# A change to a kernel

A Trainium2 kernel in raw Bass. Each change is traced through the code before it is run; then its result is given, and at the end why.

## The inputs

From the reference program:

~~~python
D_MODEL = 2048
BATCH = 1
SEQ = 256
DEPTH = 2
N_META = 16
N_A = DEPTH // 2
N_B = DEPTH - N_A
HG_KDIM = 128
HG_HEADS = D_MODEL // HG_KDIM
HG_FDIM = HG_HEADS * HG_KDIM
HG_VDIM = D_MODEL // HG_HEADS
CHUNK = 64
FOX_HEADS = 16
FOX_HDIM = D_MODEL // FOX_HEADS
Q_BLOCK = 128
EPS = 1e-6
MASK_VALUE = -1e30
DEPTH_2 = 1
HYENA_WIDTH = 1024
HYENA_ORDER = 2
HYENA_EMB = 33
HYENA_FILTER_HIDDEN = 64
HYENA_FAST_DECAY = 0.3
HYENA_SLOW_DECAY = 1.5
HYENA_TARGET = 1e-2
MLSTM_WIDTH = 1024
MLSTM_HEADS = 4
MLSTM_HEAD_DIM = MLSTM_WIDTH // MLSTM_HEADS
MLSTM_CHUNK = 128
N_MLSTM_GATES = 4 * MLSTM_HEADS
SHORT_CONV = 3
SHORT_CONV_CH = 3 * HYENA_WIDTH + 2 * MLSTM_WIDTH
IN_COLS = SHORT_CONV_CH + 2 * MLSTM_WIDTH + N_MLSTM_GATES + 2 * D_MODEL
FFN_HIDDEN = -(-8 * D_MODEL // (3 * 256)) * 256
RMS_EPS = 1e-6
_drawn_inputs = setup_inputs
def setup_inputs(seed=0):
    out = dict(first_inputs(seed))
    for name, value in second_inputs(seed + 1).items():
        if name != "x":
            out[name + "_2"] = value
    return out
def setup_inputs(seed=0):
    import zlib
    import numpy as np
    out = dict(_drawn_inputs(seed))
    spreads = {}
    factors = {'gamma_lb': 6.844,
     'a_norm': 3.129,
     'a_out_norm': 4.174,
     'kv_norm': 8.0,
     'fox_b_f': 4.451,
     'fox_k_norm': 8.0,
     'b_norm': 8.0,
     'b_q_norm': 8.0,
     'filt_freq1_2': 30.072,
     'filt_freq2_2': 30.968,
     'norm1_w_2': 8.0,
     'w_in_2': 3.483,
     'conv_w_2': 3.466,
     'conv_b_2': 64.0,
     'filt_w1_2': 3.624,
     'filt_b1_2': 4.386,
     'filt_w2_2': 3.616,
     'filt_b2_2': 8.0,
     'filt_w3_2': 3.584,
     'hyena_bias_2': 5.976,
     'mlstm_gate_bias_2': 64.0,
     'w_branch_a_2': 3.52,
     'w_branch_b_2': 64.0,
     'w_out_2': 3.473,
     'norm2_w_2': 64.0,
     'w_gate_up_2': 33.992,
     'w_down_2': 34.008}
    for name, (base, spread) in spreads.items():
        noise = np.random.default_rng([zlib.crc32(name.encode()), seed]).standard_normal(out[name].shape)
        drawn = base * np.exp(spread * noise) if base else spread * noise
        out[name] = jnp.asarray(drawn.astype(out[name].dtype))
    for name, factor in factors.items():
        out[name] = (out[name] * factor).astype(out[name].dtype)
    return out
~~~

## The kernel

This version passes the check below. Parts that the changes do not touch are left out, as marked.

~~~python
from contextlib import ExitStack
import numpy as np
import concourse.bass as bass
from concourse import mybir
F32 = mybir.dt.float32
F32R = mybir.dt.float32r
U32 = mybir.dt.uint32
ALU = mybir.AluOpType
ACT = mybir.ActivationFunctionType
X = mybir.AxisListType.X
P = 128
D = 2048
# ... lines 13 to 15 left out
HEADS = 16
# ... lines 17 to 35 left out
                  ("filt_b1", 1), ("filt_f1", 1), ("filt_b2", 1), ("filt_f2", 1), ("gate_b", 1)):
    COLS[_name] = _n
    _n += _w
NPARAM = _n
TWO_PI_A = 6.28125
TWO_PI_B = float(np.float32(np.round((2 * np.pi - TWO_PI_A) * 2 ** 21) / 2 ** 21))
TWO_PI_C = float(np.float32(2 * np.pi - TWO_PI_A - TWO_PI_B))
ROUND = 1.5 * 2 ** 23
PI_BELOW = 3.1415925
class Product:
    chunks = 0
    uses = [0, 0]
    def __init__(self, pairs, k_chunks, tok0, tokens, x_tile=0):
        self.c0, self.pairs, self.k_chunks = Product.chunks, pairs, k_chunks
        self.tok0, self.tokens, self.x_tile = tok0, tokens, x_tile
        self.use0 = list(Product.uses)
        self.full_rms = False
        Product.chunks += 2 * pairs * k_chunks
        Product.uses = [u + pairs for u in Product.uses]
    def first(self, gg, c):
        return self.c0 + gg * self.k_chunks + c
    def slot(self, gg, c):
        return self.first(gg, c) % RING
    def index(self, p, gg, c):
        return p * (2 * self.k_chunks) + self.first(gg, c)
    def landings(self, p, gg, c):
        return p * (2 * self.k_chunks // RING) + (self.first(gg, c) // RING + 1)
class Mini:
    def __init__(self, tok0, tokens):
        self.c0, self.tok0, self.tokens = Product.chunks, tok0, tokens
        self.use0 = list(Product.uses)
        Product.chunks += 2
        Product.uses = [Product.uses[0] + 1, Product.uses[1]]
class Columns:
    def __init__(self, n_tiles, tok0, tokens, per_tile=2):
        self.c0, self.n_tiles, self.tok0, self.tokens = Product.chunks, n_tiles, tok0, tokens
        self.per_tile = per_tile
        self.use0 = list(Product.uses)
        self.full_rms = False
        Product.chunks += per_tile * n_tiles
    def done(self, tile):
        return self.c0 + self.per_tile * (tile + 1) + RING
class HeadPlan:
    def __init__(self, prologue, fills):
        self.prologue, self.fills = prologue, fills
        used = prologue
        self.prepared, self.closes = [], {}
        ahead = RING
        self.first_preps = range(ahead, used // 2 + RING)
        ahead = self.first_preps.stop
        n_chunks = (prologue + sum(a + b for a, b in fills)) // 2
        for i, (a, b) in enumerate(fills):
            slots = []
            for units in (used, used + a):
                stop = min(units // 2 + RING, n_chunks)
                slots.append(range(ahead, stop))
                ahead = stop
            self.prepared.append(slots)
            used += a + b
            for tile in range(n_chunks // 2):
                if tile not in self.closes and used >= 4 * tile + 4:
                    self.closes[tile] = i
        assert ahead == n_chunks
    def tiles_at(self, i, slot):
        before = self.prologue + sum(a + b for a, b in self.fills[:i])
        lower = 0 if i == 0 and slot == 0 else before if slot else before - self.fills[i - 1][1]
        upper = before + slot * self.fills[i][0]
        return [tile for tile in range(len(self.closes)) if lower < 4 * tile + 4 <= upper]
# ... lines 104 to 110 stand in the diff
    p["a_in"] = Product(6, 8, 0, T)
    p["a_z"] = Columns(HEADS, 0, T)
    p["a_out"] = Product(2, 8, 0, T)
    p["kv"] = Product(4, 8, 0, T)
    p["fl"] = Mini(0, T)
    p["b_in"] = Columns(2 * HEADS, META, SEQ)
    p["b_out"] = Product(2, 8, 0, SEQ)
    p["w2"] = Product(7, 8, 0, SEQ)
    p["gates"] = Mini(0, SEQ)
    p["mg"] = Product(4, 8, 0, SEQ)
    p["br_b"] = Columns(NT, 0, SEQ, 1)
    p["br_a"] = Product(2, 4, 0, SEQ, x_tile=HT)
    p["out2"] = Product(2, 8, 0, SEQ)
    p["gate_up"] = Product(11, 8, 0, SEQ)
    p["down"] = Product(2, 22, 0, SEQ)
    return p
def program(nc, stream, h_in, params, consts, masks_a, mask_fox, mask_ml, dft, windows, z_pos, w1, w2, w3, gain_f, out):
    prod = layout()
    n_chunks = Product.chunks
    assert n_chunks % RING == 0 and tuple(stream.shape) == (n_chunks, P, CHUNK)
    pieces = {"a_in": 4, "a_out": 4, "kv": 4, "b_in": 4, "b_out": 4, "w2": 4, "branches": 4, "out2": 4,
              "gate_up": 4}
    piece0, x_split = {}, {}
    total = 0
    for name, n in pieces.items():
        piece0[name], total = total, total + n
        x_split[name] = total
    with ExitStack() as ctx:
        sems = {}
        def S(name):
            if name not in sems:
                sems[name] = ctx.enter_context(nc.semaphore(name))
            return sems[name]
        def sb(stack, name, shape, dt=F32):
            return stack.enter_context(nc.sbuf_tensor(name, shape, dt))
        raw = [sb(ctx, f"raw{i}", [P, CHUNK]) for i in range(RING)]
        hi = [sb(ctx, f"hi{i}", [P, CHUNK + 4 * STEP], F32R) for i in range(RING)]
        lo = [sb(ctx, f"lo{i}", [P, CHUNK + 4 * STEP], F32R) for i in range(RING)]
        H = sb(ctx, "H", [P, NT, T])
        par = sb(ctx, "par", [P, NPARAM])
        cst = sb(ctx, "cst", [P, 160])
        small = sb(ctx, "small", [P, 2, T])
        eps_t = sb(ctx, "eps_t", [P, 1])
        ident_r = sb(ctx, "ident_r", [P, HEADS], F32R)
        h2_sum = sb(ctx, "h2_sum", [P, SEQ])
        h2_dif = sb(ctx, "h2_dif", [P, SEQ])
        ident = cst[:, 0:128]
        ones = cst[:, 143:144]
        all_ones = ones.to_broadcast([P, P])
        PS = ctx.enter_context(nc.psum_tensor("PS", [P, 8, 512], F32))
        def pc(name, i, rows=slice(0, P)):
            return par[rows, COLS[name] + i:COLS[name] + i + 1]
        b_bank = (0, 1, 5, 6) * 7 + (0, 1, 0, 1)
        def b_roots(batch, n):
            t = (b_N if batch % 2 else BZ)[:, :, :].rearrange("p h t -> p (h t)")
            return t[:, 0:8 * n].rearrange("p (h t) -> p h t", h=8)
        def b_squared(n):
            return (BK, n, T) if n < HEADS else (BQ, n - HEADS, SEQ)
        def one_hot(i):
            return cst[:, 128 + 15 - i:128 + 31 - i]
        def pick(i, rows):
            return cst[0:rows, i:i + 1].to_broadcast([rows, P])
        with ExitStack() as ph:
            sb(ph, "m_pad0", [P, 1072])
            m_VT = sb(ph, "m_VT", [P, 2, MH, 2 * P + 1])
            m_P = [sb(ph, f"m_P{s}", [P, 2, SEQ]) for s in range(2)]
            sb(ph, "m_pad1", [P, 1336])
# ... lines 178 to 292 left out
        for name in ("a_in", "a_out", "kv", "b_in", "b_out", "w2", "out2", "gate_up"):
# ... lines 294 to 312 left out
        def follow(eng, q, chunk, before, parts, mid=lambda: None, at=2, early={}, late={}, ready=0, nth=2):
# ... lines 314 to 400 left out
        def _(act):
# ... lines 402 to 417 left out
            def prep(k):
                act.wait_ge(landed[k % RING], 16 * (k // RING + 1))
                act.wait_ge(chunk_used, k + 1)
                act.activation(halves(hi, k % RING, tokens_of(k)), raw_halves(k % RING), ACT.Copy).then_inc(hi_ready, 1)
            def mini(m):
                for c in range(2):
                    prep(m.c0 + c)
# ... lines 425 to 525 left out
            for k in range(RING):
                if k == RING - 1:
                    tail()
                prep(q.c0 + k)
# ... lines 530 to 533 left out
            for k in A_PLAN.first_preps[:2]:
                prep(q.c0 + k)
            a_exps(1)
            for k in A_PLAN.first_preps[2:]:
                prep(q.c0 + k)
            for i in range(HEADS):
# ... lines 540 to 547 left out
                for k in A_PLAN.prepared[i][0]:
                    prep(q.c0 + k)
                if i == HEADS - 1:
                    for k in range(2):
                        prep(prod["a_out"].c0 + k)
                if i >= 2:
                    a_out_copy(i - 2)
                for k in A_PLAN.prepared[i][1]:
                    prep(q.c0 + k)
# ... lines 557 to 591 left out
                if n >= HEADS and n % 2 == 0:
                    act.wait_ge(S("b_q"), h // 2 + 1)
                if n >= 4:
                    act.wait_ge(S("b_sum"), n - 3)
                act.activation(b_SQ[n % 4][:, 0:w], x[:, h, :], ACT.Square).then_inc(S("b_sq"), 1)
            def b_log(n):
                act.wait_ge(S("b_sum"), n + 1)
                if n == HEADS:
                    act.wait_ge(S("b_kn"), 8)
                if n == HEADS + 8:
                    act.wait_ge(S("b_kn"), HEADS)
                w = b_squared(n)[2]
                act.activation(b_roots(n // 8, w)[:, n % 8, :], PS[:, b_bank[n], 0:w], ACT.Ln, bias=eps_t[:, :],
                               scale=1.0 / P).then_inc(S("b_log"), 1)
                if n % 8 == 7:
                    act.wait_ge(S("b_log"), n + 1)
                    t = b_roots(n // 8, w)
                    act.activation(t, t, ACT.Exp, scale=-0.5).then_inc(S("b_root"), 1)
            b_pieces = [input_piece("b_in", 2, BN, SEQ, k, mini_piece_free("b_in")) for k in range(4)]
            prep(q.c0)
            prep(q.c0 + 1)
            for k in (0, 1):
                b_pieces[k]()
            prep(q.c0 + 2)
            for k in (2, 3):
                b_pieces[k]()
            prep(q.c0 + 3)
            for k in range(2 * HEADS):
                if k < HEADS:
                    b_square(k)
                elif k > HEADS and k < 2 * HEADS - 1:
                    b_square(k - 1)
                if k == 2:
                    b_mid()
                if k in (8, 14):
                    filter_sine(k // 14)
                if 3 <= k < HEADS + 3:
                    b_log(k - 3)
                elif k > HEADS + 3:
                    b_log(k - 4)
                prep(q.c0 + k + 4)
            for n in (2 * HEADS - 2, 2 * HEADS - 1):
                b_square(n)
            for n in (2 * HEADS - 4, 2 * HEADS - 3):
                b_log(n)
            def b_gate(m):
                act.wait_ge(S("b_z"), m + 1)
                act.activation(BZ[:, 2 * m:2 * m + 2, :], BZ[:, 2 * m:2 * m + 2, :], ACT.Silu).then_inc(S("b_act"), 1)
            def b_split(g):
                act.wait_ge(S("b_y"), 4 * g + 4)
                hi_part(x_hi_flat, g, SEQ, BZ[:, 4 * g:4 * g + 4, :])\
                    .then_inc(S("xh_ready"), 1)
            def b_pt_copy(h):
                act.wait_ge(S("b_pt"), h + 1)
                if h >= 2:
                    act.wait_ge(S("b_o"), h - 1)
                act.activation(b_PT[h % 2][:, 0:384], PS[:, 6, 0:384], ACT.Copy).then_inc(S("b_pta"), 1)
            z0 = q.c0 + 2 * HEADS
            for k in B_PLAN.first_preps:
                prep(z0 + k)
            for n in (2 * HEADS - 2, 2 * HEADS - 1):
                b_log(n)
            act.wait_ge(S("b_cleared"), 1)
            for i in range(HEADS):
                s = i % 2
                act.wait_ge(S("b_vt"), i + 1)
                if i >= 2:
# ... lines 659 to 669 stand in the diff
                act.activation(b_L[s][:, 0:144], b_L[s][:, 0:144], ACT.Exp, bias=b_st[:, s, 0, 0:1],
# ... lines 671 to 678 stand in the diff
            def b_first():
                act.wait_ge(chunk_used, prod["b_out"].c0 + RING - 1)
                b_split(0)
            def b_last():
                b_split(1)
                b_pt_copy(HEADS - 1)
                b_gate(HEADS // 2 - 1)
            def b_rest():
                act.wait_ge(chunk_used, prod["b_out"].c0 + RING)
                b_split(2)
            w2_late, w2_early, w2_last = input_pieces("w2", (3, 2), MG, META, SEQ)
            follow(act, prod["b_out"], chunk, lambda: None, [(2, nothing)],
                   early={2: b_first, 3: b_last, 4: b_rest, 6: lambda: b_split(3)}, late=w2_late, ready=2)
            q = prod["w2"]
            def silu_qk(p, gg):
                act.wait_ge(S("conv_step"), p * 24 + (12 * gg + 12))
                dst = QK[:, bass.ds((p - 3) * 8 + 4 * gg, 4), :]
                act.activation(dst, dst, ACT.Silu).then_inc(S("m_qk"), 1)
            tail_w2 = follow(act, q, chunk, w2_last,
                             [(3, nothing), (2, silu_qk), (1, nothing), (1, through(q, MO, 6, ACT.Sigmoid, "m_o"))],
                             lambda: rms(2, SEQ), at=3, early=w2_early, nth=5)
            mini(prod["gates"])
            def gate_rows():
                act.wait_ge(S("m_gates_scaled"), 1)
                for d in range(2):
                    for k in range(2):
                        r = 32 * (2 * d + k)
                        act.activation(MR[:, d, k, :], small[r:r + MH, 0, 0:SEQ], ACT.Identity,
                                       bias=pc("gate_b", 0, slice(r, r + MH))).then_inc(S("m_gates"), 1)
            def gate_logs():
                act.wait_ge(S("m_abs"), 1)
                own(act.activation(MR[:, :, 3, :], MR[:, :, 2, :], ACT.Exp, scale=-1.0))
                act.activation(MR[:, :, 3, :], MR[:, :, 3, :], ACT.Ln, bias=ones[0:MH, 0:1]).then_inc(S("m_ln"), 1)
            q = prod["mg"]
            tail_mg = follow(act, q, chunk, lambda: None, [(4, through(q, MG, 0, ACT.Sigmoid, "merge_gates"))],
                             early={3: tail_w2, 4: gate_rows, 6: gate_logs}, nth=5)
            def mixers():
                def values(b):
                    act.wait_ge(S("m_vt"), b + 1)
                    act.activation(m_VT[:, b // 2, 2 * (b % 2):2 * (b % 2) + 2, 0:2 * P],
                                   PS[:, 4 + b, :].rearrange("p (h v) -> p h v", h=2), ACT.Copy).then_inc(S("m_v"), 1)
                def weights(n):
                    h, d, s = n // 2, n % 2, n % 2
                    act.wait_ge(S("m_arg"), n + 1)
                    if n >= 2:
                        act.wait_ge(S("m_p"), n - 1)
                    for st in range(2):
                        k = 8 * d + 4 * st + h
                        act.activation(m_W[s][:, st, :], m_NM[s][:, st, :], ACT.Exp, bias=m_C[:, k:k + 1])\
                            .then_inc(S("m_w"), 1)
                def forward(h):
                    act.wait_ge(S("m_r"), 2 * h + 1)
                    if h:
                        act.wait_ge(S("m_y"), 2 * h)
                    for tb in range(2):
                        act.activation(m_FW[:, tb, :], PS[:, 4 + tb, 0:2 * P], ACT.Identity, scale=m_R[:, 2 * h, tb:tb + 1])\
                            .then_inc(S("m_fw"), 1)
                act.wait_ge(S("m_ct"), 1)
                act.activation(m_C[:, :], PS[:, 3, 0:16], ACT.Copy).then_inc(S("m_c"), 1)
                act.activation(m_F[:, :], PS[:, 3, 16:32], ACT.Exp).then_inc(S("m_c"), 1)
                act.wait_ge(S("m_c"), 2)
                for n in range(2 * MH + 1):
                    if n < 2 * MH:
                        weights(n)
                    if n < 2:
                        for b in (n, n + 2):
                            values(b)
# ... lines 746 to 765 left out
                def ahead(fs):
                    for f in fs:
                        prep(q.c0 + RING + f)
# ... lines 769 to 794 left out
            for k in range(RING):
                prep(q.c0 + k)
# ... lines 797 to 847 left out
        def _(dve):
# ... lines 849 to 866 left out
            def prep(k):
                dve.wait_ge(hi_ready, k + 1)
                dve.wait_ge(chunk_used, k + 1)
                dve.tensor_tensor(halves(lo, k % RING, tokens_of(k)), raw_halves(k % RING),
                                  halves(hi, k % RING, tokens_of(k)).bitcast(F32), ALU.subtract).then_inc(lo_ready, 1)
            def mini(m):
                for c in range(2):
                    prep(m.c0 + c)
# ... lines 875 to 1056 left out
            def a_gate_out(tile):
                dve.wait_ge(chunk_used, q.done(tile))
# ... lines 1059 to 1074 left out
            for k in range(RING):
                if k == RING - 1:
                    tail()
                prep(q.c0 + k)
# ... lines 1079 to 1082 left out
            for k in A_PLAN.first_preps[:2]:
                prep(q.c0 + k)
            a_diffs(1)
            for k in A_PLAN.first_preps[2:]:
                prep(q.c0 + k)
            for i in range(HEADS):
# ... lines 1089 to 1097 left out
                for k in A_PLAN.prepared[i][0]:
                    prep(q.c0 + k)
                if i == HEADS - 1:
                    for k in range(2):
                        prep(prod["a_out"].c0 + k)
# ... lines 1103 to 1106 left out
                for k in A_PLAN.prepared[i][1]:
                    prep(q.c0 + k)
# ... lines 1109 to 1128 left out
            def b_input():
# ... lines 1130 to 1132 left out
                prep(q.c0 + 2)
                for k in (2, 3):
                    input_piece("b_in", BN, SEQ, k)()
                prep(q.c0 + 3)
# ... lines 1137 to 1158 left out
            def b_pair(dst, m, tile, name):
                dve.wait_ge(chunk_used, q.done(tile + 2 * m + 1))
# ... lines 1161 to 1167 left out
            def b_query_norm(h):
                dve.wait_ge(S("b_root"), h // 8 + 3)
                dve.scalar_tensor_tensor(out=BQ[:, h, :], in0=BQ[:, h, :], scalar=b_gq[:, h:h + 1],
                                         in1=b_roots(h // 8 + 2, SEQ)[:, h % 8, :], op0=ALU.mult, op1=ALU.mult)\
                    .then_inc(S("b_qn"), 1)
            def b_pt_copy(h):
                dve.wait_ge(S("b_pt"), h + 1)
                if h >= 2:
                    dve.wait_ge(S("b_o"), h - 1)
                dve.tensor_copy(b_PT[h % 2][0:16, 384:640], PS[0:16, 7, 0:256]).then_inc(S("b_ptb"), 1)
            def b_logits(h):
                s = h % 2
                dve.wait_ge(S("b_s"), h + 1)
                if h == 0:
                    dve.wait_ge(S("mask_fox_landed"), 16)
                if h >= 2:
                    dve.wait_ge(S("b_pt"), h - 1)
                for i, (a, b) in enumerate(((0, 144), (144, 416))):
                    dve.scalar_tensor_tensor(out=b_L[s][:, a:b], in0=PS[:, 4, a:b],
                                             scalar=b_FQ[:, HEADS * i + h:HEADS * i + h + 1],
                                             in1=fox_m[:, a:b], op0=ALU.add, op1=ALU.add).then_inc(S("b_logit"), 1)
                dve.wait_ge(S("b_logit"), 2 * (h + 1))
                for i, (a, b) in enumerate(((0, 144), (144, 416))):
                    dve.tensor_reduce(b_st[:, s, 0, i:i + 1], b_L[s][:, a:b], X, ALU.max, negate=True)\
                        .then_inc(S("b_max"), 1)
            def b_probs(h):
                s = h % 2
                dve.wait_ge(S("b_exp"), 2 * (h + 1))
                own(dve.reciprocal(b_st[:, s, 2, :], b_st[:, s, 1, :]))
                for i, (a, b) in enumerate(((0, 144), (144, 416))):
                    dve.tensor_scalar(b_L[s][:, a:b], b_L[s][:, a:b], b_st[:, s, 2, i:i + 1], None, ALU.mult)\
                        .then_inc(S("b_p"), 1)
            def b_product(h):
                dve.wait_ge(S("b_o"), h + 1)
                dve.wait_ge(S("b_act"), h // 2 + 1)
                dve.tensor_tensor(BZ[:, h, :], PS[:, 7, SEQ:2 * SEQ], BZ[:, h, :], ALU.mult).then_inc(S("b_y"), 1)
            def b_split(g):
                lo_piece("b_out", g, BZ[:, 4 * g:4 * g + 4, :], SEQ)
            def b_clear():
                dve.wait_ge(S("xl_ready"), x_split["b_in"])
                own(dve.memset(F_parts[:, :, :].bitcast(F32), 0.0))
                for s in range(2):
                    own(dve.memset(b_PT[s][:, 384:640], 0.0))
            def b_clear_late():
                for s in range(2):
                    own_last(dve.memset(b_VT[s][:, 256:384], 0.0))
                own_wait()
                dve.sem_inc(S("b_cleared"), 1)
            prep(q.c0)
            prep(q.c0 + 1)
            b_input()
            for k in range(2 * HEADS):
                if k % 4 == 0 and k:
                    b_pair(BQ, k // 4 - 1, 0, "b_q")
                if k == 1:
                    b_clear()
                if k == 2:
                    b_mid()
                if k in (8, 14):
                    filter_argument(k // 14)
                prep(q.c0 + k + 4)
                for first, h0, norm in ((12, 0, b_key_norm), (20, 8, b_key_norm), (28, 0, b_query_norm)):
                    if first <= k < first + 4:
                        norm(h0 + 2 * (k - first))
                        norm(h0 + 2 * (k - first) + 1)
            b_pair(BQ, HEADS // 2 - 1, 0, "b_q")
            dve.wait_ge(S("f_t"), 1)
            dve.tensor_copy(b_FQ[:, :], PS[:, 4, 0:2 * HEADS]).then_inc(S("f_q"), 1)
            dve.wait_ge(S("f_q"), 1)
            b_clear_late()
            z0 = q.c0 + 2 * HEADS
# ... lines 1239 to 1265 stand in the diff
                b_product(HEADS - 2)
            def b_rest():
                b_split(2)
                b_product(HEADS - 1)
            w2_late, w2_early, w2_last = input_pieces("w2", 2, "norm1", MG, META, SEQ, lambda: tail_b())
            tail_b = follow(dve, prod["b_out"], chunk, lambda: None,
                            [(2, residual(prod["b_out"], "norm1", MG, META, SEQ))],
                            early={2: b_first, 3: b_last, 4: b_rest, 6: lambda: b_split(3)}, late=w2_late, ready=2)
            q = prod["w2"]
            def conv(dst_tiles, tile0):
                rest = MG[:, 2 * NT - GROUP:2 * NT, :]
                def after(p, gg):
                    group_done(dve, q, p, gg)
                    dve.tensor_tensor(rest, bank_group(gg, SEQ),
                                      small[:, 1, 0:SEQ].unsqueeze(1).to_broadcast([P, GROUP, SEQ]), ALU.mult)\
                        .then_inc(bank_free[gg], 1)
                    dve.wait_ge(bank_free[gg], p + (q.use0[gg] + 2))
                    def dst(j, a, b):
                        return dst_tiles[:, bass.ds(p * 8 + (4 * gg + j - tile0), 1), a:b].rearrange("p o t -> p (o t)")
                    def src(j, a, b):
                        return rest[:, j, a:b]
                    def col(name, j, k=0):
                        return par[:, bass.ds(p * 8 + (4 * gg + j + COLS[name] + 40 * k), 1)]
                    steps = p * 24 + 12 * gg
                    for j in range(GROUP):
                        dve.tensor_scalar(dst(j, 0, SEQ), src(j, 0, SEQ), col("conv_w", j, 1), col("conv_b", j),
                                          ALU.mult, ALU.add).then_inc(S("conv_step"), 1)
                    dve.wait_ge(S("conv_step"), steps + 4)
                    for j in range(GROUP):
                        dve.scalar_tensor_tensor(out=dst(j, 1, SEQ), in0=src(j, 0, SEQ - 1), scalar=col("conv_w", j, 0),
                                                 in1=dst(j, 1, SEQ), op0=ALU.mult, op1=ALU.add)\
                            .then_inc(S("conv_step"), 1)
                    dve.wait_ge(S("conv_step"), steps + 8)
                    for j in range(GROUP):
                        dve.scalar_tensor_tensor(out=dst(j, 0, SEQ - 1), in0=src(j, 1, SEQ), scalar=col("conv_w", j, 2),
                                                 in1=dst(j, 0, SEQ - 1), op0=ALU.mult, op1=ALU.add)\
                            .then_inc(S("conv_step"), 1)
                    dve.wait_ge(S("conv_step"), steps + 12)
                return after
            tail_w2 = follow(dve, q, chunk, w2_last,
                             [(3, conv(HY, 0)), (2, conv(QK, 3 * HT)), (1, scaled(q, MV, 5)), (1, scaled(q, MO, 6))],
                             lambda: rms(2, SEQ), at=3, early=w2_early)
            mini(prod["gates"])
            def mlstm_gates():
                dve.wait_ge(chunk_used, prod["gates"].c0 + 2 + RING)
                own(dve.tensor_tensor(small[:, 0, 0:SEQ], PS[:, 0, 0:SEQ], small[:, 1, 0:SEQ], ALU.mult),
                    "m_gates_scaled", 1)
                dve.sem_inc(bank_free[0], 1)
            one = ones[0:MH, 0:1].to_broadcast([MH, SEQ])
            def way(d, k):
                return MR[:, 0, k, :] if d == 0 else MR[:, 1, k, ::-1]
            def gate_sizes():
                dve.wait_ge(S("m_gates"), 4)
                dve.scalar_tensor_tensor(out=MR[:, :, 2, :], in0=MR[:, :, 1, :], scalar=-1.0, in1=MR[:, :, 1, :],
                                         op0=ALU.mult, op1=ALU.max).then_inc(S("m_abs"), 1)
            def gate_sums():
                dve.wait_ge(S("m_ln"), 1)
                own(dve.scalar_tensor_tensor(out=MR[:, :, 1, :], in0=MR[:, :, 1, :], scalar=0.0, in1=MR[:, :, 3, :],
                                             op0=ALU.min, op1=ALU.subtract))
                for d in range(2):
                    own(dve.tensor_tensor_scan(way(d, 2), one, way(d, 1), 0.0, ALU.mult, ALU.add))
                own(dve.tensor_tensor(MR[:, :, 0, :], MR[:, :, 0, :], MR[:, :, 2, :], ALU.subtract))
            def gate_maxima():
                for d in range(2):
                    own(dve.tensor_tensor_scan(way(d, 3), way(d, 0), way(d, 0), 0.0, ALU.max, ALU.max))
                own(dve.tensor_scalar(MR[:, :, 3, :], MR[:, :, 3, :], -1.0, None, ALU.mult))
                own(dve.tensor_tensor(MR[:, :, 1, :], MR[:, :, 3, :], MR[:, :, 2, :], ALU.subtract))
# ... lines 1333 to 1391 left out
            def hyena():
# ... lines 1393 to 1441 left out
                def filled(f):
                    dve.wait_ge(chunk_used, q.done(f))
# ... lines 1444 to 1447 left out
                def ahead(f):
                    prep(q.c0 + RING + f)
# ... lines 1450 to 1506 left out
            for k in range(RING - 1):
                prep(q.c0 + k)
            tail_mg()
            mlstm(lambda: prep(q.c0 + RING - 1))
# ... lines 1511 to 1564 left out
        def _(pe):
# ... lines 1566 to 1735 left out
            done = a_gate_units(0, A_PLAN.prologue)
            pe.wait_ge(bank_free[1], q.use0[1] + 1)
            for i in range(HEADS):
# ... lines 1739 to 1741 left out
                done = a_gate_units(done, A_PLAN.fills[i][0])
# ... lines 1743 to 1746 left out
                done = a_gate_units(done, A_PLAN.fills[i][1])
# ... lines 1748 to 1780 left out
                pe.wait_ge(S("b_kn"), h + 1)
                if h == 0:
                    pe.wait_ge(S("f_parts"), 3)
                    pe.wait_ge(S("f_q"), 1)
                else:
                    pe.wait_ge(S("b_logit"), 2 * h)
                for k in range(2):
                    pe.matmul(PS[:, 4, 0:416], pick_r(h), F_parts[:, k, :], start=k == 0, stop=False)
                for i, (a, b) in enumerate(((0, 144), (144, 416))):
                    ins = pe.matmul(PS[:, 4, a:b], BQ[:, h, 128 * i:128 * i + 128], BK[:, h, 0:b - a], start=False,
                                    stop=i == 1)
                ins.then_inc(S("b_s"), 1)
            def b_turn(h):
                L = b_L[h % 2]
                pe.wait_ge(S("b_p"), 2 * (h + 1))
                if h >= 1:
                    pe.wait_ge(S("b_y"), min(h, HEADS - 2))
                    pe.wait_ge(S("b_pta"), h)
                    pe.wait_ge(S("b_ptb"), h)
                pe.transpose(PS[0:16, 7, 0:128], L[:, 0:16], ident)
                pe.transpose(PS[0:16, 7, 128:256], L[:, 144:160], ident)
                pe.transpose(PS[:, 6, 256:384], L[:, 288:416], ident)
                pe.transpose(PS[:, 6, 0:128], L[:, 16:144], ident)
                pe.transpose(PS[:, 6, 128:256], L[:, 160:288], ident).then_inc(S("b_pt"), 1)
            def b_outputs(h):
                vt, pt = b_VT[h % 2], b_PT[h % 2]
                pe.wait_ge(S("b_pta"), h + 1)
                pe.wait_ge(S("b_ptb"), h + 1)
                pe.wait_ge(S("b_v"), 2 * (h + 1))
                if h >= 1:
                    pe.wait_ge(S("b_y"), h)
                pe.matmul(PS[:, 7, SEQ:2 * SEQ], vt[:, 256:384], pt[:, 384:640], start=True, stop=False)
                pe.matmul(PS[:, 7, SEQ:2 * SEQ], vt[:, 0:128], pt[:, 0:256], start=False, stop=False)
                pe.matmul(PS[:, 7, SEQ + 128:2 * SEQ], vt[:, 128:256], pt[:, 256:384], start=False, stop=True)\
                    .then_inc(S("b_o"), 1)
            def b_query_bank(chunk):
                m = chunk // 4
                if chunk == 0:
                    pe.wait_ge(bank_free[0], prod["fl"].use0[0] + 1)
                elif chunk % 4 == 0 and m >= 2:
                    pe.wait_ge(S("b_q"), m - 1)
                return 2 + m % 2, SEQ * (chunk // 2 % 2)
            def b_gate_units(first, n):
                for u in range(first, first + n):
                    chunk = u // 2
                    m = chunk // 4
                    if u % 8 == 0:
                        if m < 2:
                            pe.wait_ge(S("b_q"), HEADS // 2 - 1 + m)
                        else:
                            pe.wait_ge(S("b_z"), m - 1)
                    columns(q, 2 * HEADS + chunk, 2 + m % 2, SEQ * (chunk // 2 % 2), range(4 * (u % 2), 4 * (u % 2) + 4))
                return first + n
            for k in range(2 * HEADS):
                columns(q, k, *b_query_bank(k), pieces=q.x_ready if k < 2 else None)
                if k >= 2:
                    b_sum(k - 2)
                if k == 5:
                    filter_layer_1()
                if k == 11:
                    filter_layer_2()
            done = b_gate_units(0, 4)
            b_sum(2 * HEADS - 2)
            b_sum(2 * HEADS - 1)
            pe.wait_ge(bank_free[1], q.use0[1] + 1)
            pe.wait_ge(S("f_sum"), 1)
            for i, (a, b) in enumerate(((16, 144), (144, 272))):
                ins = pe.transpose(PS[:, 4, HEADS * i:HEADS * i + HEADS], F_row[:, 5, a:b], ident[0:HEADS, 0:HEADS])
# ... lines 1849 to 1862 stand in the diff
            product(prod["w2"], between={6: lambda: squares_sum(2, MG, SEQ), 7: lambda: pe.wait_ge(S("rms_ready"), 3)})
            mini(prod["gates"])
            product(prod["mg"])
            def m_scores(h):
                if h >= 2:
                    pe.wait_ge(S("m_p"), 2 * (h - 1))
                for st in range(2):
                    for k in range(2):
                        ins = pe.matmul(PS[:, h % 2, SEQ * st:SEQ * st + SEQ],
                                        QK[:, HT + 2 * h + k, 128 * st:128 * st + 128], QK[:, 2 * h + k, :],
                                        start=k == 0, stop=k == 1)
                ins.then_inc(S("m_s"), 1)
            def m_spread(n):
                h, d = n // 2, n % 2
                if n:
                    pe.wait_ge(S("m_arg"), n)
                pe.matmul(PS[:, 2, 0:SEQ], pick(h, MH), MR[:, d, 3, :], start=True, stop=True).then_inc(S("m_spread"), 1)
            def m_numerators(n):
                h, d = n // 2, n % 2
                w = m_P[n % 2]
                pe.wait_ge(S("m_p"), n + 1)
                if n == 0:
                    pe.wait_ge(S("m_ones"), 1)
                if n < 2:
                    pe.wait_ge(S("m_v"), 4)
                elif d == 0:
                    pe.wait_ge(S("m_fw"), 2 * h)
                else:
                    pe.wait_ge(S("m_y"), 2 * h)
                for tb in range(2):
                    for st in range(2):
                        ins = pe.matmul(PS[:, 4 + 2 * d + tb, 0:2 * P + 1], w[:, st, 128 * tb:128 * tb + 128], m_VT[:, st, h, :],
                                        start=st == 0, stop=st == 1)
                ins.then_inc(S("m_num"), 1)
            def m_turn(h):
                pe.wait_ge(S("m_y"), 2 * h + 2)
                if h:
                    pe.wait_ge(S("m_out"), h)
                for a in range(2):
                    for tb in range(2):
                        ins = pe.transpose(PS[:, 3, SEQ * a + 128 * tb:SEQ * a + 128 * tb + 128],
                                           m_Y[:, tb, 128 * a:128 * a + 128], ident)
                ins.then_inc(S("m_yt"), 1)
            pe.wait_ge(S("m_rows"), 1)
            pe.wait_ge(bank_free[0], prod["br_a"].use0[0] + 1)
            for row in range(2):
                for d in range(2):
                    for st in range(2):
                        k = 16 * row + 8 * d + 4 * st
                        ins = pe.transpose(PS[:, 3, k:k + 4], MR[:, d, row, 128 * st:128 * st + 128], ident[0:MH, 0:MH])
            ins.then_inc(S("m_ct"), 1)
            m_spread(0)
            pe.wait_ge(bank_free[1], prod["br_a"].use0[1] + 1)
            for b in range(4):
                for k in range(4):
                    t = 4 * (b % 2) + k
                    ins = pe.transpose(PS[:, 4 + b, 128 * k:128 * k + 128], MV[:, t, 128 * (b // 2):128 * (b // 2) + 128], ident)
                ins.then_inc(S("m_vt"), 1)
            pe.wait_ge(S("m_qk"), 4)
            m_scores(0)
            m_spread(1)
            m_scores(1)
            for n in range(2 * MH):
                if n in (3, 5):
                    m_scores(n // 2 + 1)
                if n + 2 < 2 * MH:
                    m_spread(n + 2)
                m_numerators(n)
# ... lines 1931 to 2126 left out
~~~

## The check

Each version is built for the chip and then run in the instruction-level simulator with its race detector on. The run must end, and the outputs must be finite and agree with the reference within bounds. A version can fail by a data race, a semaphore race, a deadlock, NaN or inf, wrong values, a read of memory that it has not written, or a refusal by the build. The simulator fills memory that was never written with NaN and refuses most reads of bytes that still belong to an earlier tile. The race detector takes semaphore waits and drains, with what follows from them, as order. Queue order serves between TensorE's matmuls and transposes, except in the row-tile case below; on another engine it does not order a compute instruction's write after an earlier compute instruction's read, whatever the distance. It also counts as data races, when nothing orders them, two engines on one PSUM bank and 32-partition quadrant, reads included; two matmuls from different row tiles of one tiling mode into one bank and quadrant; and two Pool instructions in which different Q7 cores both read or both write the same 16 partitions, the cores being counted from each operand's start partition. A wait on an engine's compute instruction covers its earlier compute instructions. Most reads of SBUF or PSUM bytes last written under another tensor's name are refused, padding included.

## Change 1, to the kernel above

~~~diff
--- before.py
+++ after.py
@@ -104,7 +104,7 @@
     def pairs_at(self, i):
         return [m for m in range(len(self.closes) // 2) if self.closes[2 * m + 1] == i]
 A_PLAN = HeadPlan(8, [(2, 2)] * 8 + [(2, 1)] * 8)
-B_PLAN = HeadPlan(6, [(2, 2)] * 10 + [(2, 1)] * 6)
+B_PLAN = HeadPlan(6, [(0, 4)] * 9 + [(0, 3)] * 6 + [(0, 4)])
 def layout():
     Product.chunks, Product.uses = 0, [0, 0]
     p = {}
@@ -659,11 +659,6 @@
                     act.wait_ge(S("b_o"), i - 1)
                 act.activation(b_VT[s][:, 0:256], PS[:, 5, 128:384], ACT.Copy).then_inc(S("b_v"), 1)
                 act.activation(b_VT[s][0:16, 256:384], PS[0:16, 5, 0:128], ACT.Copy).then_inc(S("b_v"), 1)
-                for k in B_PLAN.prepared[i][0]:
-                    prep(z0 + k)
-                if i == HEADS - 1:
-                    for k in range(2):
-                        prep(prod["b_out"].c0 + k)
                 if i >= 1:
                     b_pt_copy(i - 1)
                 act.wait_ge(S("b_max"), 2 * (i + 1))
@@ -671,8 +666,11 @@
                                accum_out=b_st[:, s, 1, 0:1]).then_inc(S("b_exp"), 1)
                 act.activation(b_L[s][:, 144:416], b_L[s][:, 144:416], ACT.Exp, bias=b_st[:, s, 0, 1:2],
                                accum_out=b_st[:, s, 1, 1:2]).then_inc(S("b_exp"), 1)
-                for k in B_PLAN.prepared[i][1]:
+                for k in (*B_PLAN.prepared[i][0], *B_PLAN.prepared[i][1]):
                     prep(z0 + k)
+                if i == HEADS - 1:
+                    for k in range(2):
+                        prep(prod["b_out"].c0 + k)
                 for m in B_PLAN.pairs_at(i):
                     if m < HEADS // 2 - 1:
                         b_gate(m)
@@ -1239,27 +1237,25 @@
             for k in B_PLAN.first_preps:
                 prep(z0 + k)
             for i in range(HEADS):
-                for k in B_PLAN.prepared[i][0]:
+                if i >= 2:
+                    b_product(i - 2)
+                b_logits(i)
+                if i >= 1:
+                    b_pt_copy(i - 1)
+                for k in (*B_PLAN.prepared[i][0], *B_PLAN.prepared[i][1]):
                     prep(z0 + k)
+                b_probs(i)
                 if i == HEADS - 1:
                     for k in range(2):
                         prep(prod["b_out"].c0 + k)
-                if i >= 1:
-                    b_pt_copy(i - 1)
-                b_logits(i)
-                for k in B_PLAN.prepared[i][1]:
-                    prep(z0 + k)
-                b_probs(i)
-                if 8 <= i + 1 < HEADS:
-                    b_query_norm(i + 1)
+                if 8 <= i + 2 < HEADS:
+                    b_query_norm(i + 2)
                 for m in B_PLAN.pairs_at(i):
                     if m < HEADS // 2 - 1:
                         b_pair(BZ, m, HEADS, "b_z")
-                if 1 <= i < HEADS - 1:
-                    b_product(i - 1)
             def b_first():
+                b_split(0)
                 b_pair(BZ, HEADS // 2 - 1, HEADS, "b_z")
-                b_split(0)
             def b_last():
                 b_split(1)
                 b_pt_copy(HEADS - 1)
@@ -1849,14 +1845,14 @@
             ins.then_inc(S("f_t"), 1)
             done = b_gate_units(done, B_PLAN.prologue - done)
             for i in range(HEADS):
+                if i >= 2:
+                    b_outputs(i - 2)
                 b_values(i)
-                done = b_gate_units(done, B_PLAN.fills[i][0])
                 b_scores(i)
                 if i >= 1:
                     b_turn(i - 1)
                 done = b_gate_units(done, B_PLAN.fills[i][1])
-                if i >= 1:
-                    b_outputs(i - 1)
+            b_outputs(HEADS - 2)
             b_turn(HEADS - 1)
             pe.wait_ge(S("b_z"), HEADS // 2)
             product(prod["b_out"], between={1: lambda: b_outputs(HEADS - 1)})
~~~

### Trace

1. The hunks, in order.
 - `B_PLAN`: fills become nine (0,4), six (0,3), one (0,4). This moves gate units, `prepared`, `closes`, `pairs_at`; PSUM banks 2 and 3, rings `hi`/`lo`, `chunk_used`.
 - ACT loop: the slot 0 preps and the two `b_out` preps move behind the exps.
 - DVE loop: `b_product(i - 2)` opens the iteration, then `b_logits(i)`, `b_pt_copy(i - 1)`, preps, `b_probs(i)`, with the query norm two heads ahead. Touches `BZ`, `BQ`, `b_L`, `b_PT`, banks 4 and 7.
 - DVE `b_first`: `b_split(0)` precedes `b_pair(BZ, 7, ...)`.
 - PE loop: `b_outputs(i - 2)` at the top, one gate fill, `b_outputs(HEADS - 2)` after the loop.

2. Plan arithmetic. 6 + 36 + 18 + 4 = 64 units, so `n_chunks` = 32. Units done after i = 0..15: 10, 14, 18, 22, 26, 30, 34, 38, 42, 45, 48, 51, 54, 57, 60, 64. The b_in preps run to `q.c0 + 35`, that is z chunk 3, and `first_preps` starts at RING, so RING is 4. `first_preps` is 4..6. With a = 0 both slots have the same stop, so slot 1 is empty. i=0: stop 7, nothing. i=1: 7, 8. i=2: 9, 10. i=10: stop 26. i=14: 57//2 + 4 = 32. i=15: nothing. `assert ahead == n_chunks` holds.

3. Does a prep wait on units that PE issues too late? By `done`, `chunk_used` is chunks consumed plus RING, so prep k needs chunk k-4 consumed. Iteration i's stop is used_i//2 + 4, using only units from iterations before i. i=2: chunks 9, 10 need 5, 6; units 10..13 came at i=1. The `b_out` preps at i=15 need 30 z chunks consumed, and 60 units are done by i=14. In the other direction, fill i=1 uses chunks 5, 6, already in `first_preps`; fill i=2 uses 7, 8, prepared at i=1; fill i=15 uses 30, 31, prepared at i=14. Prep order stays ascending on ACT and DVE, so `hi_ready` and `lo_ready` count correctly.

4. ACT and DVE against each other. DVE preps of i wait on `hi_ready` before `b_probs(i)`. ACT issues those preps after the exps, which wait on `b_max` 2(i+1), incremented inside `b_logits(i)`, earlier in DVE order. ACT's earlier `b_pt_copy(i-1)` needs turn(i-1), which needs `b_p` 2i (DVE iteration i-1), `b_y` i-1 (the product at the top of DVE iteration i) and `b_ptb` i-1 (DVE iteration i-1). No cycle.

5. PE order. Old: values(i), half fill, scores(i), turn(i-1), half fill, outputs(i-1), then values(i+1). New: outputs(i-1) is the first instruction of iteration i+1, still directly before values(i+1). So, apart from the changed unit counts per trip, only the first half fill has moved. outputs(14) comes after the loop and before turn(15), as before. The head of `b_scores` and all of `b_values` are left out; their relative order has not moved.

6. Gate pairs. Pair m closes when 8m+8 units are done: m=0 at i=0, 1 at 2, 2 at 4, 3 at 6, 4 at 8, 5 at 10, 6 at 13, 7 at 15. Does a fill start on a bank not yet emptied? `pe.wait_ge(S("b_z"), m - 1)`: u=16 is met at i=2 and needs pair 0 (DVE i=0); u=24 at i=4 needs pair 1 (i=2); u=48 at i=11 needs pair 4 (i=8); u=56 at i=13 needs pair 5 (i=10). All are earlier, so each wait can be met and it keeps PE off banks 2 and 3 while DVE reads.

7. Products. `b_product(i - 2)` waits `b_o` i-1, given by outputs(i-2) at the top of PE iteration i, and `b_act` (i-2)//2 + 1. i=2 needs gate 0 (ACT i=0); i=4 gate 1 (i=2); i=12 gate 5 (i=10); i=14 and 15 gate 6 (i=13). So products 0..13 run in the loop, the same set as before. outputs(i-2) itself waits `b_y` i-2, product(i-3) of DVE iteration i-1, and `b_pta`/`b_ptb` i-1, also from iteration i-1. It closes.

8. Bank 7, where the Trainium skill's PSUM page counts any two engines on one bank and quadrant as a collision. product(i-2) reads columns 256..511; turn(i-1) writes columns 0..255 of partitions 0..15. The turn waits `b_y` i-1, so it follows that read. pt_copy(i-1) reads after `b_pt` i; the next writer, outputs(i-1), waits `b_ptb` i. The weak place is turn(15): `min(h, HEADS - 2)` is 14, so product(14) is not awaited. In DVE `b_last`, `b_pt_copy(HEADS - 1)` stands before `b_product(HEADS - 2)` and waits `b_pt` 16, which follows turn(15). Then outputs(15) waits `b_y` 15. No overlap.

9. Moved DVE copy and logits. `b_logits(i)` now precedes `b_pt_copy(i-1)`. Could scores(i) depend on that copy? In trip i PE before scores(i) waits for `b_ptb` only in outputs(i-2), needing i-1, which is pt_copy(i-2). No. `b_L[s]` is rewritten after `b_pt` i-1, so turn(i-2) has read it. `b_PT` is rewritten after `b_o` i-2, so outputs(i-3) has read it. Bank 4 is refilled only after `b_logit` 2h.

10. Query norms. New heads i+2 for i = 6..13 are 8..15, the same set one trip earlier. `b_root` 4 comes before ACT's loop. Each head's norm also precedes the logits of the head before, and scores(h) waits `b_logit` 2h, which covers it. The roots for these heads lie in `b_N`; earlier reads cannot meet a later overwrite. Pair 0 overwrites the roots in `BZ` at i=0, after DVE's own wait on `b_logit` 2, which covers the norms of heads 0..7 that read them. On DVE, queue order alone would not serve, but this wait does.

11. `b_first`. `b_pair(7)` waited for every z chunk; now `b_split(0)` writes the low parts before that wait. Can PE still be reading those x tiles? `lo_piece` is left out; it is given the piece and the source, and a low part needs the high part, whose signal is `xh_ready`. ACT raises that after `chunk_used` reaches `b_out.c0 + RING - 1`, when only the last chunk remains. With two chunks per tile, eight pieces each and sixteen x tiles, the last is an odd chunk; piece 0 fills x tiles 0..3, which the even chunk evidently reads, matching ACT's early write of the high parts. Thus the order passes through ACT, provided the unseen body waits on `xh_ready`. For deadlock: ACT needs PE's fill at i=15, which stands before PE's `b_z` 8 wait, and ACT's `b_y` 4 is long met. DVE then reaches pair 7 and releases PE.

12. Operands, shapes and allocations are unchanged, so no new legality or space question arises. The riskiest new access is the earlier low-part write of `b_split(0)`, closed by ACT's `chunk_used` wait through `xh_ready`. Next is bank 7 around turn(15), closed by the `b_pt` wait in `b_last`. Nothing printed fails; the forecast is a pass, with the left-out `lo_piece` as the main remaining doubt.

Verdict before the run: it passes the check (chance of passing: 83 in 100).

### Result

The version passed the check. It also gave the right result on a Trainium2 chip.

## Why change 1 passed

A near version deadlocked:

~~~text
DeadlockException: Deadlock detected!
simulate(): machine quiescent with 42 timeline(s) still parked — deadlock:
  core 0 I-12573: parked on SemWait { wait: SyncWait { sync_type: semaphore, id: 105, ant_name: Some("lo_ready"), wait_mode: sem_ge_imm, wait_value: Some(270), wait_reg: None }, receive_overhead_ns: 29 }
  core 0 I-125
~~~

From that version to this one:

~~~diff
--- before.py
+++ after.py
@@ -667,5 +667,5 @@
                 act.activation(b_L[s][:, 144:416], b_L[s][:, 144:416], ACT.Exp, bias=b_st[:, s, 0, 1:2],
                                accum_out=b_st[:, s, 1, 1:2]).then_inc(S("b_exp"), 1)
-                for k in B_PLAN.prepared[i][1]:
+                for k in (*B_PLAN.prepared[i][0], *B_PLAN.prepared[i][1]):
                     prep(z0 + k)
                 if i == HEADS - 1:
@@ -1243,5 +1243,5 @@
                 if i >= 1:
                     b_pt_copy(i - 1)
-                for k in B_PLAN.prepared[i][1]:
+                for k in (*B_PLAN.prepared[i][0], *B_PLAN.prepared[i][1]):
                     prep(z0 + k)
                 b_probs(i)
~~~

With `(0, 4)` fills `a` is 0, so in `for units in (used, used + a):` both slots get the same stop. The first slot takes the whole range and `ahead = stop` leaves the second empty: every z chunk after `first_preps` lies in `prepared[i][0]`. The change deletes the old slot 0 loops on ACT and DVE. What keeps it right is `for k in (*B_PLAN.prepared[i][0], *B_PLAN.prepared[i][1]):` on both engines.

The near version iterated only `prepared[i][1]`, so z chunks 7 to 31 got no `hi` or `lo` part. The products before `b_in` sum to 226 chunks, so z chunk 0 is 258 and preparation through z chunk 6 adds 265 to `lo_ready`. The message shows a wait for 270 that was never met. The start value of `lo_ready` and the lines that wait on it are not printed: counted from zero, 270 is the low part of z chunk 11; if it starts RING higher, as `chunk_used` does, 270 is that of z chunk 7, the first one missing. The message does not name the waiting engine. The gate units of trip 2 need z chunk 7, so PE likely stuck there.

With the union, each fill finds its chunks prepared before the loop or in an earlier trip, and each prep needs only a chunk consumed in an earlier trip: chunks 9 and 10 of trip 2 wait for 5 and 6, consumed in trip 1. The rule, that a wait needs its increments issued, comes from the code and the message.

The trace in hindsight. Steps 2 and 3 decided it: step 2 saw that "slot 1 is empty", and step 3 matched preps with fills. One detail of step 3 is false: "fill i=15 uses 30, 31, prepared at i=14". Trip 13 starts with 54 units, so its stop is 31 and it prepares 29 and 30; trip 14 prepares 31 alone. The order still holds. Step 11 rested on the left-out `lo_piece` and on the guess that the even chunk reads x tiles 0 to 3; the pass shows that no race was found there, though not by which line. The trace named no fault. The chip's right result is a separate observation.

To carry over. When fills of a schedule become zero, recompute which slot of the derived plan holds the work, and check that each engine still iterates that slot before the first consumer waits on it.
